# A change to a kernel

A Trainium2 kernel in Tile for eight cores. Each change is traced through the code before it is run; then its result is given, and at the end why.

## The inputs

From the reference program:

~~~python
D_MODEL = 1024
BATCH = 1
SEQ = 256
DEPTH = 1
CHUNK = 64
N_META = 16
CONV_CH = D_MODEL
CONV_WIDTH = 31
FOX_HEADS = 16
FOX_HEAD_DIM = 64
FOX_WIDTH = FOX_HEADS * FOX_HEAD_DIM
Q_BLOCK = 128
N_EXPERTS = 32
TOP_K = 4
D_EXPERT = D_MODEL
SWIGLU_ALPHA = 1.702
SWIGLU_LIMIT = 7.0
MOE_BLOCK = 256
RMS_EPS = 1e-5
LN_EPS = 1e-5
FORGET_BIAS_INIT = 3.0
OFF_GLU = 0
OFF_Q = OFF_GLU + 2 * CONV_CH
OFF_K = OFF_Q + FOX_WIDTH
OFF_V = OFF_K + FOX_WIDTH
OFF_F = OFF_V + FOX_WIDTH
OFF_GA = OFF_F + FOX_HEADS
OFF_GB = OFF_GA + D_MODEL
IN_COLS = OFF_GB + D_MODEL
kernel_name = 'hybrid_conv_fox_moe_streaming_block'
_drawn_inputs = setup_float32
def setup_float32(seed: int = 0) -> dict:
    key = jax.random.key(0)
    ks = jax.random.split(key, 24)
    f32 = jnp.float32
    nrm = lambda k, shape, s: jax.random.normal(k, shape, f32) * s
    b_in = nrm(ks[4], (DEPTH, IN_COLS), 0.02).at[:, OFF_F:OFF_GA].add(FORGET_BIAS_INIT)
    return {
        'x': nrm(ks[0], (BATCH, SEQ, D_MODEL), 1.0),
        'meta_tokens': nrm(ks[1], (N_META, D_MODEL), 1.0),
        'attn_norm_g': 1.0 + nrm(ks[2], (DEPTH, D_MODEL), 0.05),
        'w_in': nrm(ks[3], (DEPTH, D_MODEL, IN_COLS), D_MODEL ** -0.5),
        'b_in': b_in,
        'conv_w': nrm(ks[5], (DEPTH, CONV_WIDTH, CONV_CH), CONV_WIDTH ** -0.5),
        'conv_b': nrm(ks[6], (DEPTH, CONV_CH), 0.02),
        'conv_ln_g': 1.0 + nrm(ks[7], (DEPTH, CONV_CH), 0.05),
        'conv_ln_b': nrm(ks[8], (DEPTH, CONV_CH), 0.02),
        'w_conv_out': nrm(ks[9], (DEPTH, CONV_CH, D_MODEL), CONV_CH ** -0.5),
        'w_attn_out': nrm(ks[10], (DEPTH, FOX_WIDTH, D_MODEL), FOX_WIDTH ** -0.5),
        'w_mix_out': nrm(ks[11], (DEPTH, D_MODEL, D_MODEL), D_MODEL ** -0.5),
        'ffn_norm_g': 1.0 + nrm(ks[12], (DEPTH, D_MODEL), 0.05),
        'router_w': nrm(ks[13], (DEPTH, D_MODEL, N_EXPERTS), D_MODEL ** -0.5),
        'router_b': nrm(ks[14], (DEPTH, N_EXPERTS), 0.01),
        'w_gu': nrm(ks[15], (DEPTH, N_EXPERTS, D_MODEL, 2 * D_EXPERT), D_MODEL ** -0.5),
        'b_gu': nrm(ks[16], (DEPTH, N_EXPERTS, 2 * D_EXPERT), 0.01),
        'w_down': nrm(ks[17], (DEPTH, N_EXPERTS, D_EXPERT, D_MODEL), D_EXPERT ** -0.5),
        'b_down': nrm(ks[18], (DEPTH, N_EXPERTS, D_MODEL), 0.01),
        'final_norm_g': 1.0 + nrm(ks[19], (D_MODEL,), 0.05),
    }
def setup_float32(seed=0):
    import zlib
    import numpy as np
    out = dict(_drawn_inputs(seed))
    spreads = {}
    factors = {'b_gu': 8.0, 'b_down': 8.0}
    for name, (base, spread) in spreads.items():
        noise = np.random.default_rng([zlib.crc32(name.encode()), seed]).standard_normal(out[name].shape)
        drawn = base * np.exp(spread * noise) if base else spread * noise
        out[name] = __import__('jax').numpy.asarray(drawn.astype(out[name].dtype))
    for name, factor in factors.items():
        out[name] = (out[name] * factor).astype(out[name].dtype)
    return out
def setup_inputs():
    return {k: jnp.asarray(v).astype(jnp.bfloat16) for k, v in setup_float32(0).items()}
~~~

## The kernel

This version passes the check below. Parts that the changes do not touch are left out, as marked.

~~~python
import contextlib
import concourse.bass as bass
from concourse import mybir
BF = mybir.dt.bfloat16
F32 = mybir.dt.float32
OP = mybir.AluOpType
AF = mybir.ActivationFunctionType
AXL = mybir.AxisListType
GROUP = [list(range(8))]
AX = ("core_a", "core_b", "hbm")
CAP = 64
NE = 4
def input_shard_spec():
    return {
        "w_gu": (None, AX, None, None),
        "w_down": (None, AX, None, None),
        "b_gu": (None, AX, None),
        "b_down": (None, AX, None),
        "conv_w": (None, None, AX),
        "conv_b": (None, AX),
        "conv_ln_g": (None, AX),
        "conv_ln_b": (None, AX),
# ... lines 23 to 26 left out
def kernel(tc, ins, outs):
# ... lines 28 to 30 left out
    with es:
        const = es.enter_context(tc.tile_pool(name="const", bufs=1))
        wp = es.enter_context(tc.tile_pool(name="wp", bufs=8))
        sp_pid = nc.sync.partition_id()
        gp = nc.gpsimd
        mid = contextlib.ExitStack()
        early = mid.enter_context(tc.tile_pool(name="early", bufs=1))
        xt = early.tile([128, 2, 1024], BF, name="xt")
        mt = early.tile([16, 1024], BF, name="mt")
        weights = [[wp.tile([128, 8, 1024], BF, name="wt") for _ in range(3)]]
# ... lines 41 to 44 left out
        rowa = early.tile([39, 128], BF, name="rowa")
        rowb = early.tile([10, 128], BF, name="rowb")
# ... lines 47 to 50 left out
        wf = early.tile([128, 8, 2], BF, name="wf")
        bf2 = early.tile([2, 1], BF, name="bf2")
        wgrp = {}
        chain = []
        DEPTH = 4
        def sload(out, in_, throttle=True):
            d = nc.sync.dma_start(out=out, in_=in_)
            if throttle and len(chain) >= DEPTH:
                tc.add_manual_dep(d.ins, chain[-DEPTH].ins.name, mybir.DependencyInfo(mybir.DependencyClass.Sync, mybir.DependencyReason.DATA), reason="dma depth")
            chain.append(d)
        def wcols(name, off, throttle=True):
            w = early.tile([128, 8, 128], BF, name="w_" + name, tag="wg", bufs=5)
            for hf in range(2):
                sload(w[:, 4 * hf:4 * hf + 4, :], win[:, 4 * hf:4 * hf + 4, bass.ds(sp_pid * 128 + off, 128)], throttle)
            wgrp[name] = w
# ... lines 66 to 68 left out
        wcols("k", 3072, False)
        nc.sync.dma_start(out=wf[:], in_=win[:, :, bass.ds(sp_pid * 2 + 5120, 2)])
        nc.sync.dma_start(out=rowb[0:5, :], in_=b_in[0, 0:5120].rearrange("(g c) -> g c", c=1024)[:, bass.ds(sp_pid * 128, 128)])
        nc.sync.dma_start(out=rowb[5:7, :], in_=b_in[0, 5136:7184].rearrange("(g c) -> g c", c=1024)[:, bass.ds(sp_pid * 128, 128)])
        nc.sync.dma_start(out=bf2[:], in_=b_in[0, bass.ds(sp_pid * 2 + 5120, 2)].rearrange("(h o) -> h o", o=1))
        wcols("q", 2048)
        wcols("v", 4096)
        wco = const.tile([128, 8, 128], BF, name="wco")
        wao = const.tile([128, 8, 128], BF, name="wao")
        for w, nm in ((wco, "w_conv_out"), (wao, "w_attn_out")):
            for hf in range(2):
                sload(w[:, 4 * hf:4 * hf + 4, :], ins[nm][0].rearrange("(k p) c -> p k c", p=128)[:, 4 * hf:4 * hf + 4, :])
        wmix = const.tile([128, 1024], BF, name="wmix")
        sload(wmix[:], ins["w_mix_out"][0])
        wcols("ga", 5136)
        wcols("gb", 6160)
        smalls = []
        xo = const.tile([128, 256], BF, name="xo")
        for c in range(4):
            smalls.append((xo[32 * c:32 * c + 32, :], ins["x"][0].rearrange("(t r) n -> t r n", t=2)[:, bass.ds(sp_pid * 16, 16), c * 256:c * 256 + 256]))
        grow = const.tile([4, 2, 256], BF, name="grow")
        rw = const.tile([128, 8, 32], BF, name="rw")
        rbb = const.tile([32, 32], BF, name="rbb")
        bgg = const.tile([8, NE, 128], BF, name="bgg")
        bgu = const.tile([8, NE, 128], BF, name="bgu")
        bdn = const.tile([NE, 1024], BF, name="bdn")
        smalls.append((rw[:].rearrange("p (c h) e -> p c (h e)", h=2), ins["router_w"][0].rearrange("(c p h) e -> p c (h e)", c=4, h=2)))
        smalls.append((rbb[:], ins["router_b"][0].unsqueeze(0).to_broadcast([32, 32])))
        smalls.append((grow[:, 0, :], ins["ffn_norm_g"][0].rearrange("(c n) -> c n", c=4)))
        smalls.append((grow[:, 1, :], ins["final_norm_g"].rearrange("(c n) -> c n", c=4)))
        smalls.append((bgg[:], ins["b_gu"][0][:, 0:1024].rearrange("e (j p) -> j e p", p=128)))
        smalls.append((bgu[:], ins["b_gu"][0][:, 1024:2048].rearrange("e (j p) -> j e p", p=128)))
        smalls.append((bdn[:], ins["b_down"][0]))
        def wload(out, in_, throttle):
            sload(out, in_, throttle)
            if smalls and len(chain) % 2:
                o, i = smalls.pop(0)
                nc.sync.dma_start(out=o, in_=i)
        def load_expert(e, tiles, load, k0=0):
            for k in range(k0, 8):
                load(tiles[0][:, k, :], ins["w_gu"][0, e, k * 128:(k + 1) * 128, 0:1024])
            if e < NE - 1:
                for k in range(8):
                    load(tiles[1][:, k, :], ins["w_gu"][0, e, k * 128:(k + 1) * 128, 1024:2048])
            else:
                wuv = ins["w_gu"][0, e, :, 1024:2048].rearrange("(k p) c -> p k c", p=128)
                for q in range(4):
                    for hf in range(2):
# ... lines 117 to 123 left out
        for e in range(NE):
            if e > 0:
                weights.append([wp.tile([128, 8, 1024], BF, name="wt") for _ in range(3)])
            load_expert(e, weights[e], lambda o, i: wload(o, i, e < 3), 2 if e == 0 else 0)
        warm = const.tile([128, 2], F32, name="warm")
        nc.vector.memset(warm[:], 0.0)
        ident = const.tile([128, 128], BF, name="ident")
        gp.memset(ident[:], 1.0)
        gp.affine_select(out=ident[:], in_=ident[:], pattern=[[-1, 128]], compare_op=OP.is_equal, fill=0.0, base=0, channel_multiplier=1)
        onesf = const.tile([128, 128], F32, name="onesf")
        nc.vector.memset(onesf[:], 1.0)
        mhalf = const.tile([128, 3], F32, name="mhalf")
        nc.vector.memset(mhalf[:], -0.5)
        identf = const.tile([128, 128], F32, name="identf")
        gp.tensor_copy(identf[:], ident[:])
        cmask = const.tile([128, 128], BF, name="cmask")
        gp.memset(cmask[:], 0.0)
        gp.affine_select(out=cmask[:], in_=cmask[:], pattern=[[-1, 128]], compare_op=OP.is_ge, fill=-1.0e30, base=0, channel_multiplier=1)
        selh = early.tile([2, 2, 128], BF, name="selh")
        for h in range(2):
            gp.tensor_copy(selh[:, h, :], ident[0:2, h:h + 1].to_broadcast([2, 128]))
        lnw = const.tile([128, 1], BF, name="lnw")
        gp.memset(lnw[:], 1.0 / 1024)
        ones4 = early.tile([2, 272], F32, name="ones4")
        gp.memset(ones4[:], 1.0)
        for i, nm in enumerate(("conv_b", "conv_ln_g", "conv_ln_b")):
            gp.dma_start(out=rowb[7 + i:8 + i, :], in_=ins[nm][:, :])
        ps = mid.enter_context(tc.tile_pool(name="ps", bufs=2, space=bass.MemoryType.PSUM))
        BA, BB, BQ, BK, BV, BGA, BGB, CB, LG, LB = range(10)
        ET = mybir.EngineType
        order = tc.manual_schedule(engines={ET.PE, ET.Activation, ET.DVE})
        order.__enter__()
        V, A, T = nc.vector, nc.scalar, nc.tensor
        sqj = early.tile([128, 1024], BF, name="sqj")
        sqk = early.tile([128, 1024], BF, name="sqk", tag="dg")
        ssq = early.tile([128, 4], F32, name="ssq")
        gp.memset(ssq[:], 1.0)
        glu = early.tile([128, 286], BF, name="glu")
# ... lines 162 to 164 left out
        def spin(p, n):
            for _ in range(n):
                T.matmul(p[:, 0:256], ob16[:, 0:128], ob16, start=True, stop=True, skip_group_check=True)
        spin(ps.tile([128, 512], F32, name="acc"), 20)
        pra = ps.tile([128, 39], BF, name="tr")
        T.transpose(pra[:], rowa[:], ident[0:39, 0:39])
        cola = const.tile([128, 8], F32, name="cola")
        V.tensor_copy(cola[:], pra[:, 0:8])
        hcw = early.tile([128, 31], F32, name="hcw")
        V.tensor_scalar(out=hcw[:], in0=pra[:, 8:39], scalar1=0.5, scalar2=None, op0=OP.mult)
        diag = early.tile([128, 31, 128], BF, name="diag")
        def pool_diags(a, b):
            for w in range(a, b):
                gp.tensor_scalar(out=diag[:, w, :], in0=ident[:], scalar1=hcw[:, w:w + 1], scalar2=None, op0=OP.mult)
        pool_diags(0, 6)
        todo = list(range(11, 31))
        def diags(n):
            for _ in range(min(n, len(todo))):
                w = todo.pop(0)
                V.tensor_scalar(out=diag[:, w, :], in0=ident[:], scalar1=hcw[:, w:w + 1], scalar2=None, op0=OP.mult)
        xnT = early.tile([128, 8, 272], BF, name="xnT")
        for k in range(8):
            pt = ps.tile([128, 272], BF, name=("tr", "sc", "mm", "acc")[k % 4])
            ksl = slice(k * 128, (k + 1) * 128)
            T.transpose(pt[:, 0:16], mt[:, ksl], ident[0:16, 0:16])
            for t in range(2):
                T.transpose(pt[:, 16 + 128 * t:144 + 128 * t], xt[:, t, ksl], ident[:])
            if k % 2 == 0:
                V.tensor_scalar(out=xnT[:, k, :], in0=pt[:], scalar1=cola[:, k:k + 1], scalar2=None, op0=OP.mult)
# ... lines 194 to 196 left out
        V.scalar_tensor_tensor(out=sqk[:], in0=xt[:, 1, :], scalar=1.0 / 1024, in1=xt[:, 1, :], op0=OP.mult, op1=OP.mult, accum_out=ssq[:, 1:2])
        A.activation(sqj[:, 0:512], xt[:, 0, 0:512], AF.Square, scale=1.0 / 32, accum_out=ssq[:, 0:1])
        V.scalar_tensor_tensor(out=sqk[:, 0:512], in0=xt[:, 0, 512:1024], scalar=1.0 / 1024, in1=xt[:, 0, 512:1024], op0=OP.mult, op1=OP.mult, accum_out=ssq[:, 3:4])
        rst = early.tile([128, 3], F32, name="rst")
        V.tensor_scalar(out=ssq[:, 1:3], in0=ssq[:, 1:3], scalar1=1e-5, scalar2=None, op0=OP.add)
        gp.tensor_tensor(out=rst[:, 1:3], in0=ssq[:, 1:3], in1=mhalf[:, 0:2], op=OP.pow)
        V.tensor_scalar(out=ssq[:, 0:1], in0=ssq[:, 0:1], scalar1=ssq[:, 3:4], scalar2=1e-5, op0=OP.add, op1=OP.add)
        gp.tensor_tensor(out=rst[:, 0:1], in0=ssq[:, 0:1], in1=mhalf[:, 0:1], op=OP.pow)
        for w in range(6, 11):
            A.mul(diag[:, w, :], ident[:], hcw[:, w:w + 1])
        rbc = early.tile([128, 272], F32, name="rbc")
        def mm8(name, lo=0):
            w = wgrp[name]
            p = ps.tile([128, 272], F32, name="mm")
            for k in range(8):
                T.matmul(p[:, 0:272 - lo], w[:, k, :], xnT[:, k, lo:272], start=(k == 0), stop=(k == 7))
            return p
        def scaled(name, p, lo=0):
            o = early.tile([128, 272], F32, name="o_" + name, tag="o", bufs=3)
            V.tensor_tensor(out=o[:, 0:272 - lo], in0=p[:, 0:272 - lo], in1=rbc[:, lo:272], op=OP.mult)
            return o
        pb = mm8("b")
        pa = mm8("a")
        dgr = early.tile([128, 272], F32, name="dgr")
        diags(2)
        V.tensor_scalar(out=dgr[:, 144:272], in0=ident[:], scalar1=rst[:, 1:2], scalar2=None, op0=OP.mult)
        V.tensor_scalar(out=dgr[0:16, 0:16], in0=ident[0:16, 0:16], scalar1=rst[0:16, 2:3], scalar2=None, op0=OP.mult)
        diags(1)
        V.tensor_scalar(out=dgr[:, 16:144], in0=ident[:], scalar1=rst[:, 0:1], scalar2=None, op0=OP.mult)
        prb = ps.tile([128, 272], F32, name="tr")
        T.matmul(prb[:, 0:16], onesf[0:16, :], dgr[0:16, 0:16], start=True, stop=True)
        T.matmul(prb[:, 16:272], onesf[:], dgr[:, 16:272], start=True, stop=True)
        prow = ps.tile([128, 10], BF, name="tr")
        T.transpose(prow[:], rowb[:], ident[0:10, 0:10])
        pf = ps.tile([128, 272], F32, name="acc")
        for k in range(8):
            T.matmul(pf[0:2, :], wf[:, k, :], xnT[:, k, :], start=(k == 0), stop=(k == 7))
        A.copy(rbc[:], prb[:])
        diags(3)
        colv = const.tile([128, 10], F32, name="colv")
        V.tensor_copy(colv[:], prow[:])
        half = const.tile([128, 10], F32, name="half")
        V.tensor_scalar(out=half[:], in0=colv[:], scalar1=0.5, scalar2=None, op0=OP.mult)
        ob = scaled("b", pb)
        sgb = early.tile([128, 272], F32, name="sgb")
        A.activation(sgb[:], ob[:], AF.Tanh, bias=half[:, BB:BB + 1], scale=0.5)
        oa = scaled("a", pa)
        V.tensor_scalar(out=oa[:], in0=oa[:], scalar1=colv[:, BA:BA + 1], scalar2=None, op0=OP.add)
        V.scalar_tensor_tensor(out=glu[:, 14:286], in0=sgb[:], scalar=1.0, in1=oa[:], op0=OP.add, op1=OP.mult)
        pc = ps.tile([128, 256], F32, name="acc")
        diags(5)
        bff = early.tile([2, 1], F32, name="bff")
        gp.tensor_copy(bff[:], bf2[:])
        zf = early.tile([2, 272], F32, name="zf")
        V.tensor_tensor(out=zf[:], in0=pf[0:2, :], in1=rbc[0:2, :], op=OP.mult)
        V.tensor_scalar(out=zf[:], in0=zf[:], scalar1=bff[:], scalar2=None, op0=OP.add)
        za = early.tile([2, 272], F32, name="za")
# ... lines 254 to 258 left out
        V.tensor_scalar(out=zf[:], in0=zf[:], scalar1=0.0, scalar2=8.0, op0=OP.min, op1=OP.mult)
        A.activation(za[:], za[:], AF.Ln, bias=1.0)
        V.scalar_tensor_tensor(out=za[:], in0=za[:], scalar=8.0, in1=zf[:], op0=OP.mult, op1=OP.subtract)
        cum = zf
        V.tensor_tensor_scan(out=cum[:], data0=ones4[:], data1=za[:], initial=0.0, op0=OP.mult, op1=OP.add)
        ub = early.tile([128, 256], BF, name="ub")
        V.tensor_scalar(out=ub[:], in0=pc[:], scalar1=colv[:, CB:CB + 1], scalar2=None, op0=OP.add)
        usq = early.tile([128, 256], BF, name="usq")
        A.activation(usq[:], pc[:], AF.Square, bias=colv[:, CB:CB + 1])
        u = early.tile([128, 256], F32, name="u")
# ... lines 269 to 271 left out
        pst = ps.tile([128, 4], F32, name="tr")
# ... lines 273 to 276 left out
        stl = early.tile([128, 4], F32, name="stl")
        V.tensor_copy(stl[:], pst[:])
        stall = const.tile([128, 8, 4], F32, name="stall")
# ... lines 280 to 284 left out
        kT = early.tile([128, 272], BF, name="kT")
# ... lines 286 to 288 left out
        qT = early.tile([128, 256], BF, name="qT")
        V.tensor_scalar(out=qT[:], in0=oq[:, 0:256], scalar1=colv[:, BQ:BQ + 1], scalar2=None, op0=OP.add)
        chi = early.tile([2, 272], BF, name="chi")
        A.copy(chi[:], cum[:])
        clo = early.tile([2, 272], BF, name="clo")
        V.tensor_tensor(out=clo[:], in0=cum[:], in1=chi[:], op=OP.subtract)
        mx = early.tile([128, 4], F32, name="mx")
        sm = early.tile([128, 4], F32, name="sm")
        pT_A = early.tile([128, 2, 256], BF, name="pT_A")
        pT_M = early.tile([16, 2, 256], BF, name="pT_M")
        pT_B = early.tile([128, 2, 128], BF, name="pT_B")
        sps, prs = [], []
        def scores(i):
            qt, h = i // 2, i % 2
            nk = 144 + 128 * qt
            sp = ps.tile([128, 272], F32, name="sc")
# ... lines 305 to 311 left out
            p = early.tile([128, 272], BF, name="P%d" % i)
            A.activation(p[:, 0:nk], sp[:, 0:nk], AF.Exp, bias=mx[:, i:i + 1], scale=0.125, accum_out=sm[:, i:i + 1])
            prs.append(p)
        def normalise(i):
            nk = 144 + 128 * (i // 2)
            p = prs[i]
            V.reciprocal(sm[:, i:i + 1], sm[:, i:i + 1])
            V.tensor_scalar(out=p[:, 0:nk], in0=p[:, 0:nk], scalar1=sm[:, i:i + 1], scalar2=None, op0=OP.mult)
# ... lines 320 to 322 left out
        for i, (lo, n) in enumerate(((0, 16), (16, 128), (144, 128))):
            pv = ps.tile([128, 272], F32, name="mm")
            for k in range(8):
                T.matmul(pv[0:n, 0:128], xnT[:, k, lo:lo + n], wgrp["v"][:, k, :], start=(k == 0), stop=(k == 7))
            v = early.tile([128, 128], BF, name="v%d" % i)
            A.mul(v[0:n, :], pv[0:n, 0:128], rst[0:n, (2, 0, 1)[i]:(2, 0, 1)[i] + 1])
            vt.append(v)
        st = early.tile([128, 4], F32, name="st")
        V.reduce_sum(st[:], stall[:].rearrange("p r s -> p s r"), axis=AXL.X)
        msq = early.tile([128, 2], F32, name="msq")
        V.tensor_tensor(out=msq[:], in0=st[:, 0:2], in1=st[:, 0:2], op=OP.mult)
        V.tensor_tensor(out=msq[:], in0=st[:, 2:4], in1=msq[:], op=OP.subtract)
        rn = early.tile([128, 4], F32, name="rn")
        V.tensor_scalar(out=msq[:], in0=msq[:], scalar1=0.0, scalar2=1e-5, op0=OP.max, op1=OP.add)
        gp.tensor_tensor(out=rn[:, 0:2], in0=msq[:], in1=mhalf[:, 0:2], op=OP.pow)
        normalise(0)
        normalise(1)
        V.scalar_tensor_tensor(out=rn[:, 2:4], in0=st[:, 0:2], scalar=-1.0, in1=rn[:, 0:2], op0=OP.mult, op1=OP.mult)
        dg = early.tile([128, 4, 128], F32, name="dg")
# ... lines 342 to 345 left out
        tA = ps.tile([128, 2, 256], BF, name="tr")
        tM = ps.tile([16, 2, 256], BF, name="tr")
        tB = ps.tile([128, 2, 128], BF, name="mm")
        def ptrans(i):
            qt, h = i // 2, i % 2
            qs = slice(qt * 128, qt * 128 + 128)
            T.transpose(tM[:, h, qs], prs[i][:, 0:16], ident[:])
            T.transpose(tA[:, h, qs], prs[i][:, 16:144], ident[:])
            if qt == 1:
                T.transpose(tB[:, h, :], prs[i][:, 144:272], ident[:])
        ptrans(0)
        ptrans(1)
        plb = ps.tile([128, 2, 256], F32, name="acc")
# ... lines 359 to 361 left out
        V.tensor_tensor(out=u[:], in0=u[:], in1=plb[:, 0, :], op=OP.mult)
        V.tensor_tensor(out=u[:], in0=u[:], in1=plb[:, 1, :], op=OP.add)
        lth = early.tile([128, 256], F32, name="lth", tag="sgb")
        A.activation(lth[:], u[:], AF.Tanh, bias=half[:, LB:LB + 1], scale=half[:, LG:LG + 1])
        z = early.tile([128, 256], F32, name="z")
        V.tensor_scalar(out=z[:], in0=u[:], scalar1=colv[:, LG:LG + 1], scalar2=colv[:, LB:LB + 1], op0=OP.mult, op1=OP.add)
        sl = early.tile([128, 256], BF, name="sl")
        V.scalar_tensor_tensor(out=sl[:], in0=lth[:], scalar=1.0, in1=z[:], op0=OP.add, op1=OP.mult)
        sall = const.tile([128, 8, 256], BF, name="sall")
        aall = const.tile([128, 8, 256], BF, name="aall")
        def agc(dst, src, nm):
            with tc.collective(replica_groups=GROUP, shared_outs=[dst[:]], sems=1, stream=nm) as cc:
                (r,) = cc.sems
                n = cc.remote_dma_broadcast_einops(dst[:], src[:], remote_sem=r, repeat="R p f -> S p R f")
                cc.wait_inc(r, n, acquire=[dst[:]])
# ... lines 377 to 382 left out
        po = ps.tile([128, 256], F32, name="acc")
# ... lines 384 to 388 left out
        at = early.tile([128, 256], BF, name="at")
        V.tensor_scalar(out=at[:], in0=po[:], scalar1=colv[:, BV:BV + 1], scalar2=None, op0=OP.add)
        agc(aall, at, "a")
        tg = []
        for i, nm in enumerate(("ga", "gb")):
            og = scaled(nm, mm8(nm, lo=16), lo=16)
            g = const.tile([128, 256], F32, name="t" + nm)
# ... lines 396 to 400 left out
        late = mid.enter_context(tc.tile_pool(name="late", bufs=1, reuse_waits="tile"))
        ps = mid.enter_context(tc.tile_pool(name="ps2", bufs=1, space=bass.MemoryType.PSUM, reuse_waits="tile"))
        ut = late.tile([128, 128], BF, name="ut")
        gp.memset(ut[:], 1.0)
        gp.affine_select(out=ut[:], in_=ut[:], pattern=[[1, 128]], compare_op=OP.is_gt, fill=0.0, base=0, channel_multiplier=-1)
        ones = late.tile([128, 128], BF, name="ones")
        gp.memset(ones[:], 1.0)
        iota = late.tile([128, CAP], F32, name="iota")
        gp.iota(iota[:], pattern=[[1, CAP]], base=1, channel_multiplier=0, allow_small_or_imprecise_dtypes=True)
        b4 = late.tile([128, 4, 32], F32, name="b4")
        for c in range(1, 4):
            gp.tensor_tensor(out=b4[:, 0, :], in0=(identf[:, 0:32] if c == 1 else b4[:, 0, :]), in1=identf[:, 32 * c:32 * c + 32], op=OP.add)
        gp.tensor_copy(b4[:, 1:4, :], b4[:, 0:1, :].to_broadcast([128, 3, 32]))
        b4f = b4[:].rearrange("p a b -> p (a b)")
        sum32 = late.tile([128, 2, 32], BF, name="sum32")
        gp.memset(sum32[:], 0.0)
        for t in range(2):
            gp.tensor_tensor(out=sum32[:, t, 16 * t:16 * t + 16], in0=b4[:, 0, 0:16], in1=b4[:, 0, 16:32], op=OP.add)
        rwf = late.tile([128, 8, 32], F32, name="rwf")
        gp.tensor_copy(rwf[:], rw[:])
        selc = late.tile([4, 128], BF, name="selc")
        gp.memset(selc[:], 1.0)
        gp.affine_select(out=selc[:], in_=selc[:], pattern=[[1, 128]], compare_op=OP.is_ge, fill=0.0, base=0, channel_multiplier=-32)
        gp.affine_select(out=selc[:], in_=selc[:], pattern=[[-1, 128]], compare_op=OP.is_ge, fill=0.0, base=31, channel_multiplier=32)
        pA = ps.tile([128, 256], F32, name="b0")
        for k in range(8):
            nc.tensor.matmul(pA[:], wco[:, k, :], sall[:, k, :], start=(k == 0), stop=(k == 7))
        m1 = late.tile([128, 256], F32, name="m1", tag="g")
        nc.vector.scalar_tensor_tensor(out=m1[:], in0=tg[0][:], scalar=1.0, in1=pA[:], op0=OP.add, op1=OP.mult)
        pB = ps.tile([128, 256], F32, name="b1")
        for k in range(8):
            nc.tensor.matmul(pB[:], wao[:, k, :], aall[:, k, :], start=(k == 0), stop=(k == 7))
        m2 = late.tile([128, 256], F32, name="m2", tag="uu")
        nc.vector.scalar_tensor_tensor(out=m2[:], in0=tg[1][:], scalar=1.0, in1=pB[:], op0=OP.add, op1=OP.mult)
        mg = late.tile([128, 256], BF, name="mg")
        nc.vector.scalar_tensor_tensor(out=mg[:], in0=m1[:], scalar=0.5, in1=m2[:], op0=OP.mult, op1=OP.add)
        def a2a(dst, srcs, stream):
            with tc.collective(replica_groups=GROUP, shared_outs=[dst[:]], sems=1, stream=stream) as cc:
                (r,) = cc.sems
                n = 0
                for t in range(2):
                    n += cc.remote_dma_broadcast_einops(dst[:, t, :], srcs[t][:], remote_sem=r, rearrange="R (S p) n -> S (R p) n", sizes={"S": 8})
                cc.wait_inc(r, n, acquire=[dst[:]])
        def ag(dst, src, stream):
            with tc.collective(replica_groups=GROUP, shared_outs=[dst], sems=1, stream=stream) as cc:
                (r,) = cc.sems
                n = cc.remote_dma_broadcast_einops(dst, src, remote_sem=r, repeat="R (c t p) n -> S (R p) c t n", sizes={"t": 2, "p": 16})
                cc.wait_inc(r, n, acquire=[dst])
        def gather_sum(p, src):
            for t in range(2):
                for c in range(4):
                    nc.tensor.matmul(p[32 * c:32 * c + 32, :], sum32[:, t, :], src[:, t, c * 256:c * 256 + 256], start=False, stop=(t == 1), tile_position=(0, 32 * c), skip_group_check=True)
        def tok_rstd(src, tag):
            junk = late.tile([128, 256], BF, name="junk")
            sq = late.tile([128, 1], F32, name="sq" + tag)
            nc.scalar.activation(junk[:], src, AF.Square, scale=1.0 / 32, accum_out=sq[:])
            pr = ps.tile([128, 1], F32, name="b3")
            nc.tensor.matmul(pr[:], b4f, sq[:], start=True, stop=True)
            rs = late.tile([128, 1], F32, name="rs" + tag)
            nc.vector.tensor_scalar(out=sq[:], in0=pr[:], scalar1=1e-5, scalar2=None, op0=OP.add)
            gp.tensor_tensor(out=rs[:], in0=sq[:], in1=mhalf[:, 0:1], op=OP.pow)
            return rs
        mixps = []
        for t in range(2):
            mixp = late.tile([128, 1024], BF, name="mixp%d" % t)
            for hh in range(2):
                pm = ps.tile([128, 512], F32, name="b%d" % (4 + 2 * t + hh))
                nc.tensor.matmul(pm[:], mg[:, t * 128:t * 128 + 128], wmix[:, hh * 512:hh * 512 + 512], start=True, stop=True)
                if hh == 0:
                    nc.vector.tensor_scalar(out=mixp[:, 0:512], in0=pm[:], scalar1=0.5, scalar2=None, op0=OP.mult)
                else:
                    nc.scalar.mul(mixp[:, 512:1024], pm[:], 0.5)
            mixps.append(mixp)
        mixr = late.tile([128, 2, 1024], BF, name="mixr")
        a2a(mixr, mixps, "m")
        fng = late.tile([128, 2, 256], BF, name="fng")
        pfg = ps.tile([128, 2, 256], F32, name="b3")
        nc.tensor.matmul(pfg[:].rearrange("p a n -> p (a n)"), selc[:], grow[:].rearrange("c a n -> c (a n)"), start=True, stop=True)
        nc.scalar.copy(fng[:], pfg[:])
        fg = fng[:, 0, :]
        ph = ps.tile([128, 256], F32, name="b2")
        nc.tensor.matmul(ph[:], ident[:], xo[:], start=True, stop=False, skip_group_check=True)
        gather_sum(ph, mixr)
        rs = tok_rstd(ph[:], "h")
        h2f = late.tile([128, 256], F32, name="h2f")
        nc.vector.tensor_tensor(out=h2f[:], in0=ph[:], in1=fg, op=OP.mult)
        hn = late.tile([128, 256], BF, name="hn")
        nc.vector.tensor_scalar(out=hn[:], in0=h2f[:], scalar1=rs[:], scalar2=None, op0=OP.mult)
        hnall = late.tile([128, 4, 2, 256], BF, name="hnall")
        ag(hnall[:], hn[:], "h")
        h2 = late.tile([128, 256], F32, name="h2")
        nc.scalar.copy(h2[:], ph[:])
        pht = ps.tile([128, 2, 128], F32, name="b0")
        for hh in range(2):
            nc.tensor.transpose(pht[:, hh, :], h2f[:].rearrange("p (n h) -> p h n", h=2)[:, hh, :], identf[:])
        hT = late.tile([128, 2, 4, 32], F32, name="hT")
        nc.vector.tensor_copy(hT[:].rearrange("p a c b -> p (a c b)"), pht[:].rearrange("p a b -> p (a b)"))
        plg = ps.tile([32, 32], F32, name="b1")
        for hh in range(2):
            for c in range(4):
                nc.tensor.matmul(plg[:], hT[:, hh, c, :], rwf[:, c * 2 + hh, :], start=(hh + c == 0), stop=(hh == 1 and c == 3))
        lg = late.tile([32, 32], F32, name="lg")
        nc.vector.scalar_tensor_tensor(out=lg[:], in0=plg[:], scalar=rs[0:32, :], in1=rbb[:], op0=OP.mult, op1=OP.add)
        m8 = late.tile([32, 8], F32, name="m8")
        nc.vector.max(m8[:], lg[:])
        nm = late.tile([32, 1], F32, name="nm")
        nc.vector.tensor_scalar(out=nm[:], in0=m8[:, 0:1], scalar1=-1.0, scalar2=None, op0=OP.mult)
        ex = late.tile([32, 32], F32, name="ex")
        nc.scalar.activation(ex[:], lg[:], AF.Exp, bias=nm[:])
        gs = late.tile([32, 1], F32, name="gs")
        gt = late.tile([32, 32], F32, name="gt")
        nc.vector.scalar_tensor_tensor(out=gt[:], in0=lg[:], scalar=m8[:, 3:4], in1=ex[:], op0=OP.is_ge, op1=OP.mult, accum_out=gs[:])
        nc.vector.reciprocal(gs[:], gs[:])
        nc.vector.tensor_scalar(out=gt[:], in0=gt[:], scalar1=gs[:], scalar2=None, op0=OP.mult)
        gl = late.tile([128, 2, NE], F32, name="gl")
        with tc.collective(replica_groups=GROUP, shared_outs=[gl[:]], sems=1, stream="g") as cc:
# ... lines 517 to 521 left out
        mk = late.tile([128, 2, NE], BF, name="mk")
        V.tensor_scalar(out=mk[:], in0=gl[:], scalar1=0.0, scalar2=None, op0=OP.is_gt)
        pp = ps.tile([128, 3, NE], F32, name="b1")
        T.matmul(pp[:, 0, :], ut[:], mk[:, 0, :], start=True, stop=True)
        T.matmul(pp[:, 1, :], ut[:], mk[:, 1, :], start=True, stop=False)
        T.matmul(pp[:, 1, :], ones[:], mk[:, 0, :], start=False, stop=True)
        T.matmul(pp[:, 2, :], ones[:], mk[:, 0, :], start=True, stop=False)
        T.matmul(pp[:, 2, :], ones[:], mk[:, 1, :], start=False, stop=True)
        pos = late.tile([128, 2, NE], F32, name="pos")
        V.scalar_tensor_tensor(out=pos[:], in0=pp[:, 0:2, :], scalar=1.0, in1=mk[:], op0=OP.add, op1=OP.mult)
        glb = late.tile([128, 2, NE], BF, name="glb")
        gp.tensor_copy(glb[:], gl[:])
        gh = late.tile([128, 2, NE], F32, name="gh")
        gp.tensor_scalar(out=gh[:], in0=gl[:], scalar1=0.5, scalar2=None, op0=OP.mult)
        def bc(ap, n):
            return ap.unsqueeze(3).to_broadcast([128, 2, n, CAP])
        def one_hot(S, es, eng):
            n = len(es)
            eng.tensor_tensor(out=S[:], in0=iota[:].unsqueeze(1).unsqueeze(1).to_broadcast([128, 2, n, CAP]), in1=bc(pos[:, :, es[0]:es[0] + n], n), op=OP.is_equal)
        def gather(S, n, xe, banks):
            per = 2 if n > 1 else 8
            for kk in range(8 // per):
                pgx = ps.tile([128, per, n * CAP], F32, name=banks[kk])
                for j in range(per):
                    k = kk * per + j
                    for t in range(2):
                        T.matmul(pgx[:, j, :], hnall[:, k // 2, t, (k % 2) * 128:(k % 2) * 128 + 128], S[:, t].rearrange("p e c -> p (e c)"), start=(t == 0), stop=(t == 1))
                if kk % 2 == 0:
                    V.tensor_copy(xe[kk][:], pgx[:])
                else:
                    A.copy(xe[kk][:], pgx[:])
        def combine_matrix(GT, S, es, eng, bank, s0=0):
            n = len(es)
            G2 = late.tile([128, 2, n, 2, CAP], BF, name="G2")
            for d in range(2):
                eng.tensor_tensor(out=G2[:, :, :, d, :], in0=S[:, :, es[0] - s0:es[0] - s0 + n, :], in1=bc(gh[:, :, es[0]:es[0] + n], n), op=OP.mult)
            pgt = ps.tile([2 * CAP, 2, n, 128], BF, name=bank)
            for t in range(2):
                for i in range(n):
                    T.transpose(pgt[:, t, i, :], G2[:, t, i].rearrange("p d c -> p (d c)"), ident[:])
            A.copy(GT[:, :, 0:n, :], pgt[:])
        pbt = ps.tile([128, 2, NE, 8], BF, name="b0")
# ... lines 564 to 566 left out
        bT = late.tile([128, 2, NE, 8], F32, name="bT")
        A.copy(bT[:], pbt[:])
        S = late.tile([128, 2, NE, CAP], BF, name="S")
        one_hot(S, range(NE), V)
        xe = [late.tile([128, 2, NE * CAP], BF, name="xe%d" % kk) for kk in range(4)]
        gather(S, NE, xe, ["b4", "b5", "b6", "b7"])
        mcnt = late.tile([1, 1], F32, name="mcnt")
        V.reduce_max(mcnt[:], pp[0:1, 2, :], axis=AXL.X)
        over = late.tile([1, 1], mybir.dt.int32, name="over")
        V.tensor_scalar(out=over[:], in0=mcnt[:], scalar1=float(CAP), scalar2=None, op0=OP.is_gt)
        def spin_late(p, start):
            T.matmul(p, ones[:], hnall[:].rearrange("p c t n -> p (c t n)")[:, 0:384], start=start, stop=True, skip_group_check=True)
        def up_half(e, w, x, bank):
            p = ps.tile([128, 8, CAP], F32, name=bank)
            for k in range(8):
                for j in range(8):
                    T.matmul(p[:, j, :], w[:, k, j * 128:j * 128 + 128], x(k), start=(k == 0 and j == 0), stop=(k == 7), skip_group_check=True)
            return p
        def biased(p, gu, e, name):
            o = late.tile([128, 8, CAP], BF, name=name)
            V.tensor_tensor(out=o[:], in0=p[:], in1=bT[:, gu, e, :].unsqueeze(2).to_broadcast([128, 8, CAP]), op=OP.add)
            return o
        def act_gate(pg, e):
            g = biased(pg, 0, e, "g")
            V.tensor_scalar(out=g[:], in0=g[:], scalar1=7.0, scalar2=None, op0=OP.min)
            tt = late.tile([128, 8, CAP], BF, name="tt")
            A.activation(tt[:], g[:], AF.Tanh, scale=0.851)
            h = late.tile([128, 8, CAP], BF, name="h", bufs=2)
            V.scalar_tensor_tensor(out=h[:], in0=tt[:], scalar=1.0, in1=g[:], op0=OP.add, op1=OP.mult)
            return h
        def act_up(pu, h, e):
            uu = biased(pu, 1, e, "uu")
            V.tensor_scalar(out=uu[:], in0=uu[:], scalar1=7.0, scalar2=-7.0, op0=OP.min, op1=OP.max)
            act = late.tile([128, 8, CAP], BF, name="act", bufs=3)
            V.scalar_tensor_tensor(out=act[:], in0=uu[:], scalar=1.0, in1=h[:], op0=OP.add, op1=OP.mult)
            return act
        def down(pyc, act, wd, c, ks):
            for k in ks:
                d = k % 2
                T.matmul(pyc[CAP * d:CAP * d + CAP, :], act[:, k, :], wd[:, 2 * c + k // 4, (k % 4) * 256:(k % 4) * 256 + 256], start=(k < 2), stop=(k >= 6), skip_group_check=True)
        def down_all(act, wd, tag, banks):
            ys = []
            for hh in range(2):
                py = ps.tile([2 * CAP, 2, 256], F32, name=banks[hh])
                for c in range(2):
                    down(py[:, c, :], act, wd, 2 * hh + c, range(8))
                y = late.tile([2 * CAP, 512], BF, name="y%s%d" % (tag, hh))
                A.copy(y[:], py[:].rearrange("p a b -> p (a b)"))
                ys.append(y)
            return ys
        def xs(e):
            return lambda k: xe[k // 2][:, k % 2, e * CAP:e * CAP + CAP]
        def down_pair(act2, wd2, banks):
            ys = []
            for hh in range(2):
                py = ps.tile([2 * CAP, 2, 256], F32, name=banks[hh])
                for c in range(2):
                    for k in range(8):
                        for d in range(2):
                            T.matmul(py[CAP * d:CAP * d + CAP, c, :], act2[d][:, k, :], wd2[d][:, 2 * (2 * hh + c) + k // 4, (k % 4) * 256:(k % 4) * 256 + 256], start=(k == 0), stop=(k == 7), skip_group_check=True)
                y = late.tile([2 * CAP, 512], BF, name="yp%d" % hh)
                A.copy(y[:], py[:].rearrange("p a b -> p (a b)"))
                ys.append(y)
            return ys
        GT = late.tile([2 * CAP, 2, 2, 128], BF, name="GT")
        GP = late.tile([2 * CAP, 2, 128], BF, name="GP")
        accs = {}
        def combine(t, GTv, ys):
            for hh in range(2):
                T.matmul(accs[t, hh][:], GTv, ys[hh][:], start=False, stop=False, skip_group_check=True)
# ... lines 637 to 640 left out
        Gp = late.tile([128, 2, 2, CAP], BF, name="Gp")
        gp.tensor_tensor(out=Gp[:], in0=S[:, :, 0:2, :], in1=bc(gh[:, :, 0:2], 2), op=OP.mult)
        pgp = ps.tile([2 * CAP, 2, 128], BF, name="b7")
# ... lines 644 to 647 left out
        pgl = ps.tile([NE, 2, 128], BF, name="b7")
        for t in range(2):
            T.transpose(pgl[:, t, :], glb[:, t, :], ident[:])
        glT = late.tile([NE, 2, 128], BF, name="glT")
# ... lines 652 to 654 left out
        for t in range(2):
            for hh in range(2):
                accs[t, hh] = ps.tile([128, 512], F32, name=("b6", "b7", "b0", "b1")[2 * t + hh])
                T.matmul(accs[t, hh][:], glT[:, t, :], bdn[:, hh * 512:hh * 512 + 512], start=True, stop=False, skip_group_check=True)
        act2 = act_up(up_half(2, weights[2][1], xs(2), "b3"), h, 2)
        wx = [wp.tile([128, 8, 1024], BF, name="wt") for _ in range(3)]
        bx = [w[0:1].rearrange("p k c -> p (k c)") for w in (wco, wao)]
        pe = late.tile([128, 2, 1], F32, name="pe")
        ge = late.tile([128, 2, 1], F32, name="ge")
        Sx = late.tile([128, 2, CAP], BF, name="Sx")
        Gx = late.tile([128, 2, CAP], BF, name="Gx")
        GTx = late.tile([CAP, 2, 128], BF, name="GTx")
        xx = late.tile([128, 8, CAP], BF, name="xx")
        ax = late.tile([128, 8, CAP], BF, name="ax")
        gx = late.tile([CAP, 512], BF, name="gx", tag="g")
        tx = late.tile([CAP, 512], BF, name="tx", tag="tt")
        ux = late.tile([CAP, 512], BF, name="ux", tag="uu")
        yx = late.tile([CAP, 1024], BF, name="yx", tag="mixp0")
        bk = [ps.tile([128, 512], F32, name="b%d" % i) for i in (2, 4, 5)]
        flag = nc.values_load(over[0:1, 0:1], min_val=0, max_val=1)
        with tc.If(flag > 0):
            with tc.For_i(0, NE) as e:
# ... lines 677 to 684 left out
                with tc.For_i(0, 3):
# ... lines 686 to 713 left out
                    for t in range(2):
                        for hh in range(2):
                            T.matmul(accs[t, hh][:], GTx[:, t, :], yx[:, hh * 512:hh * 512 + 512], start=False, stop=False, skip_group_check=True)
        for t in range(2):
            combine(t, GP[:, t, :], yp)
        y2 = down_all(act2, weights[2][2], "2", ["b4", "b5"])
        for t in range(2):
            combine(t, GT[:, t, 0, :], y2)
        pg3 = up_half(3, weights[3][0], xs(3), "b2")
        e = NE - 1
        h3 = act_gate(pg3, e)
        act3 = late.tile([128, 8, CAP], BF, name="act", bufs=3)
        wu, x3 = weights[e][1], xs(e)
        sqv = late.tile([128, 2], F32, name="sqv")
        for q in range(4):
            pub = ps.tile([128, 512], F32, name=("b3", "b4", "b5", "b3")[q])
            pu = pub[:, 0:2 * CAP].rearrange("p (j n) -> p j n", j=2)
            for k in range(8):
                for j in range(2):
                    T.matmul(pu[:, j, :], wu[:, 2 * q + k // 4, (k % 4) * 256 + j * 128:(k % 4) * 256 + j * 128 + 128], x3(k), start=(k == 0 and j == 0), stop=(k == 7), skip_group_check=True)
                if k == 3:
                    spin_late(pub[:, 128:512], False)
            uq = late.tile([128, 2, CAP], BF, name="uq", bufs=2)
# ... lines 737 to 739 left out
            if q == 1:
                pz = ps.tile([128, 256], F32, name="b2")
                T.matmul(pz[:], identf[:], h2[:], start=True, stop=False, skip_group_check=True)
        def combine_chunk(c, y):
            mo = late.tile([128, 2, 256], BF, name="moep%d" % c)
            for t in range(2):
                av = accs[t, c // 2][:, (c % 2) * 256:(c % 2) * 256 + 256]
                T.matmul(av, GT[:, t, 1, :], y[:], start=False, stop=True, skip_group_check=True)
                if t == 0:
                    V.tensor_copy(mo[:, t, :], av)
                else:
                    A.copy(mo[:, t, :], av)
            return mo
        A.activation(sqv[:, 0:1], warm[:, 1:2], AF.Sqrt)
        ylast, moeps = None, []
        for c in range(4):
            py = ps.tile([2 * CAP, 256], F32, name="b%d" % (4 + c % 2))
# ... lines 757 to 760 left out
            if c == 0:
                pz2 = ps.tile([128, 256], F32, name="b3")
                T.matmul(pz2[:], identf[:], h2[:], start=True, stop=False, skip_group_check=True)
            ylast = late.tile([2 * CAP, 256], BF, name="ysl%d" % c)
            A.copy(ylast[:], py[:])
        parts = ((0, 3), (3, 4))
        moer = [late.tile([128, c1 - c0, 2, 256], BF, name="moer%d" % i, tag=("mixr", "hT")[i]) for i, (c0, c1) in enumerate(parts)]
        yall = [late.tile([128, c1 - c0, 2, 129], F32, name="yall%d" % i, tag=("hnall", "S")[i]) for i, (c0, c1) in enumerate(parts)]
        ysq = late.tile([128, 129], F32, name="ysq")
        acc = ysq[:, 128:129]
        yo = ysq[:].bitcast(BF)[:, 0:256]
        def exchange(i):
            c0, c1 = parts[i]
            with tc.collective(replica_groups=GROUP, shared_outs=[moer[i][:]], sems=1, stream="m2%d" % i) as cc:
                (r,) = cc.sems
                n = 0
                for c in range(c0, c1):
                    n += cc.remote_dma_broadcast_einops(moer[i][:, c - c0], moeps[c][:], remote_sem=r, rearrange="R (S p) t n -> S (R p) t n", sizes={"S": 8})
                cc.wait_inc(r, n, acquire=[moer[i][:]])
        def finish(i):
            c0, c1 = parts[i]
            for p in (pz, pz2):
                for t in range(2):
                    for c in range(c0, c1):
                        T.matmul(p[32 * c:32 * c + 32, :], sum32[:, t, :], moer[i][:, c - c0, t, :], start=False, stop=(t == 1), tile_position=(0, 32 * c), skip_group_check=True)
            rows = slice(32 * c0, 32 * c1)
            V.tensor_tensor(out=yo[rows, :], in0=pz[rows, :], in1=fng[rows, 1, :], op=OP.mult)
            junk = late.tile([128, 256], BF, name="junk")
            A.activation(junk[rows, :], pz2[rows, :], AF.Square, scale=1.0 / 32, accum_out=acc[rows, :])
            ag(yall[i][:], ysq[rows, :], "y%d" % i)
# ... lines 791 to 797 left out
        V.tensor_scalar(out=sqv[:], in0=sqv[:], scalar1=1e-5, scalar2=None, op0=OP.add)
        rsv = late.tile([128, 2], F32, name="rsv")
        for t in range(2):
            A.activation(rsv[:, t:t + 1], ssq[1][:, t], AF.Sqrt, bias=sqv[:, t:t + 1])
        yt = [late.tile([128, 1024], BF, name="yt%d" % t, tag="mixp%d" % t) for t in range(2)]
# ... lines 803 to 813 left out
~~~

## The check

Each version is built for the chip and then run in the instruction-level simulator with its race detector on. The run must end, and the outputs must be finite and agree with the reference within bounds. A version can fail by a data race, a semaphore race, a deadlock, NaN or inf, wrong values, a read of memory that it has not written, or a refusal by the build. The simulator fills memory that was never written with NaN and refuses most reads of bytes that still belong to an earlier tile. Tile gives a tile its slot at its first write; tiles of one tag take their slots in the order in which the code first writes them, while other ready work may be reordered; a deadlock over slots is found when the kernel is built. The race detector takes semaphore waits and drains, with what follows from them, as order. Queue order serves between TensorE's matmuls and transposes, except in the row-tile case below; on another engine it does not order a compute instruction's write after an earlier compute instruction's read, whatever the distance. It also counts as data races, when nothing orders them, two engines on one PSUM bank and 32-partition quadrant, reads included; two matmuls from different row tiles of one tiling mode into one bank and quadrant; and two Pool instructions in which different Q7 cores both read or both write the same 16 partitions, the cores being counted from each operand's start partition. A wait on an engine's compute instruction covers its earlier compute instructions. Most reads of SBUF or PSUM bytes last written under another tensor's name are refused, padding included.

## Change 1, to the kernel above

~~~diff
--- before.py
+++ after.py
@@ -84,15 +84,13 @@
         wcols("gb", 6160)
         smalls = []
         xo = const.tile([128, 256], BF, name="xo")
-        for c in range(4):
-            smalls.append((xo[32 * c:32 * c + 32, :], ins["x"][0].rearrange("(t r) n -> t r n", t=2)[:, bass.ds(sp_pid * 16, 16), c * 256:c * 256 + 256]))
         grow = const.tile([4, 2, 256], BF, name="grow")
         rw = const.tile([128, 8, 32], BF, name="rw")
         rbb = const.tile([32, 32], BF, name="rbb")
         bgg = const.tile([8, NE, 128], BF, name="bgg")
         bgu = const.tile([8, NE, 128], BF, name="bgu")
         bdn = const.tile([NE, 1024], BF, name="bdn")
-        smalls.append((rw[:].rearrange("p (c h) e -> p c (h e)", h=2), ins["router_w"][0].rearrange("(c p h) e -> p c (h e)", c=4, h=2)))
+        smalls.append((rw[:].rearrange("p j e -> p (j e)"), ins["router_w"][0].rearrange("(p j) e -> p (j e)", j=8)))
         smalls.append((rbb[:], ins["router_b"][0].unsqueeze(0).to_broadcast([32, 32])))
         smalls.append((grow[:, 0, :], ins["ffn_norm_g"][0].rearrange("(c n) -> c n", c=4)))
         smalls.append((grow[:, 1, :], ins["final_norm_g"].rearrange("(c n) -> c n", c=4)))
@@ -139,6 +137,9 @@
         cmask = const.tile([128, 128], BF, name="cmask")
         gp.memset(cmask[:], 0.0)
         gp.affine_select(out=cmask[:], in_=cmask[:], pattern=[[-1, 128]], compare_op=OP.is_ge, fill=-1.0e30, base=0, channel_multiplier=1)
+        dv_pid = nc.vector.partition_id()
+        selx = early.tile([128, 2, 32], BF, name="selx")
+        gp.memset(selx[:], 0.0)
         selh = early.tile([2, 2, 128], BF, name="selh")
         for h in range(2):
             gp.tensor_copy(selh[:, h, :], ident[0:2, h:h + 1].to_broadcast([2, 128]))
@@ -194,6 +195,8 @@
             else:
                 A.mul(xnT[:, k, :], pt[:], cola[:, k:k + 1])
         A.activation(sqj[0:16, :], mt[:], AF.Square, scale=1.0 / 32, accum_out=ssq[0:16, 2:3])
+        for t in range(2):
+            V.tensor_copy(selx[:, t, 16 * t:16 * t + 16], ident[:, bass.ds(dv_pid * 16, 16)])
         V.scalar_tensor_tensor(out=sqk[:], in0=xt[:, 1, :], scalar=1.0 / 1024, in1=xt[:, 1, :], op0=OP.mult, op1=OP.mult, accum_out=ssq[:, 1:2])
         A.activation(sqj[:, 0:512], xt[:, 0, 0:512], AF.Square, scale=1.0 / 32, accum_out=ssq[:, 0:1])
         V.scalar_tensor_tensor(out=sqk[:, 0:512], in0=xt[:, 0, 512:1024], scalar=1.0 / 1024, in1=xt[:, 0, 512:1024], op0=OP.mult, op1=OP.mult, accum_out=ssq[:, 3:4])
@@ -217,6 +220,10 @@
             return o
         pb = mm8("b")
         pa = mm8("a")
+        pxo = ps.tile([128, 256], F32, name="sc")
+        for t in range(2):
+            for c in range(4):
+                T.matmul(pxo[32 * c:32 * c + 32, :], selx[:, t, :], xt[:, t, c * 256:c * 256 + 256], start=(t == 0), stop=(t == 1), tile_position=(0, 32 * c), skip_group_check=True)
         dgr = early.tile([128, 272], F32, name="dgr")
         diags(2)
         V.tensor_scalar(out=dgr[:, 144:272], in0=ident[:], scalar1=rst[:, 1:2], scalar2=None, op0=OP.mult)
@@ -240,6 +247,7 @@
         ob = scaled("b", pb)
         sgb = early.tile([128, 272], F32, name="sgb")
         A.activation(sgb[:], ob[:], AF.Tanh, bias=half[:, BB:BB + 1], scale=0.5)
+        A.copy(xo[:], pxo[:])
         oa = scaled("a", pa)
         V.tensor_scalar(out=oa[:], in0=oa[:], scalar1=colv[:, BA:BA + 1], scalar2=None, op0=OP.add)
         V.scalar_tensor_tensor(out=glu[:, 14:286], in0=sgb[:], scalar=1.0, in1=oa[:], op0=OP.add, op1=OP.mult)
@@ -417,7 +425,10 @@
         for t in range(2):
             gp.tensor_tensor(out=sum32[:, t, 16 * t:16 * t + 16], in0=b4[:, 0, 0:16], in1=b4[:, 0, 16:32], op=OP.add)
         rwf = late.tile([128, 8, 32], F32, name="rwf")
-        gp.tensor_copy(rwf[:], rw[:])
+        selr = late.tile([128, 4, 128], BF, name="selr", tag="G2")
+        gp.memset(selr[:], 0.0)
+        for m in range(4):
+            gp.tensor_copy(selr[:, m, :].rearrange("p (i q) -> p i q", q=4)[:, :, m], b4[:, 0, :])
         selc = late.tile([4, 128], BF, name="selc")
         gp.memset(selc[:], 1.0)
         gp.affine_select(out=selc[:], in_=selc[:], pattern=[[1, 128]], compare_op=OP.is_ge, fill=0.0, base=0, channel_multiplier=-32)
@@ -478,6 +489,11 @@
         nc.tensor.matmul(pfg[:].rearrange("p a n -> p (a n)"), selc[:], grow[:].rearrange("c a n -> c (a n)"), start=True, stop=True)
         nc.scalar.copy(fng[:], pfg[:])
         fg = fng[:, 0, :]
+        prw = ps.tile([128, 4, 64], F32, name="b6")
+        for c in range(4):
+            for m in range(4):
+                nc.tensor.matmul(prw[:, c, :], selr[32 * c:32 * c + 32, m, :], rw[32 * c:32 * c + 32, 2 * m:2 * m + 2, :].rearrange("p h e -> p (h e)"), start=(m == 0), stop=(m == 3), tile_position=(32 * c, 0), skip_group_check=True)
+        nc.scalar.copy(rwf[:].rearrange("p (c h) e -> p c (h e)", h=2), prw[:])
         ph = ps.tile([128, 256], F32, name="b2")
         nc.tensor.matmul(ph[:], ident[:], xo[:], start=True, stop=False, skip_group_check=True)
         gather_sum(ph, mixr)
@@ -519,6 +535,9 @@
             cc.wait_inc(r, n, acquire=[gl[:]])
         order = tc.manual_schedule(engines={ET.PE, ET.Activation, ET.DVE})
         order.__enter__()
+        idle = ps.tile([128, 512], F32, name="b2")
+        for _ in range(14):
+            T.matmul(idle[:], ones[:], wmix[:, 0:512], start=True, stop=True, skip_group_check=True)
         mk = late.tile([128, 2, NE], BF, name="mk")
         V.tensor_scalar(out=mk[:], in0=gl[:], scalar1=0.0, scalar2=None, op0=OP.is_gt)
         pp = ps.tile([128, 3, NE], F32, name="b1")
@@ -731,7 +750,7 @@
             for k in range(8):
                 for j in range(2):
                     T.matmul(pu[:, j, :], wu[:, 2 * q + k // 4, (k % 4) * 256 + j * 128:(k % 4) * 256 + j * 128 + 128], x3(k), start=(k == 0 and j == 0), stop=(k == 7), skip_group_check=True)
-                if k == 3:
+                if 1 <= k <= 3:
                     spin_late(pub[:, 128:512], False)
             uq = late.tile([128, 2, CAP], BF, name="uq", bufs=2)
             V.tensor_tensor(out=uq[:], in0=pu, in1=bT[:, 1, e, 2 * q:2 * q + 2].unsqueeze(2).to_broadcast([128, 2, CAP]), op=OP.add)
~~~

### Trace

1. Hunks, in order.
- Four x loads into `xo` leave `smalls`; `rw` is loaded as `(p j)` rows, so its layout changes.
- `dv_pid` and `selx` [128,2,32] BF (128 bytes) with a Pool memset.
- Two `V.tensor_copy` into `selx` with a register offset into `ident`.
- `pxo` in tag `sc`, eight matmuls.
- `A.copy(xo[:], pxo[:])`.
- `rwf` loses its Pool copy; `selr` [128,4,128] BF is added in tag `G2`, with a memset and four Pool copies.
- `prw` [128,4,64] F32 in bank `b6`, sixteen matmuls, and an ACT copy into `rwf`.
- `idle` in `b2`, fourteen matmuls.
- `spin_late` runs at k = 1, 2, 3 instead of 3.

2. `smalls` and `rw`. Does a shorter list leave a load unissued? `wload` pops an entry on odd chain lengths; seven entries remain where eleven were issued before, so the list still drains. The `rw` destination is `p (j e)`, 256 elements per partition, and the source row is 8p + j, also 256 contiguous elements. Shapes agree, and all of `rw` is written under its own name.

3. `selx`. Who writes it, and are the values right? The memset covers all 64 columns. Then t=0 writes columns 0..15 and t=1 writes columns 16..31 of its own half, from `ident[:, 16*pid : 16*pid+16]`. Pid 7 reads columns 112..127, within 128. Memset (Pool) before copy (DVE) is a tile dependency, which Tile turns into a wait. Column 16t+r selects row 16*pid+r of `xt[:, t]`, which is the token that the removed load fetched with `(t r) n`. This closes.

4. `pxo`. For c = 0..3, K is 128 and M is 32, position (0, 32c). All eight matmuls use the same row tile; outputs lie in quadrants 0, 1, 2 and 3. Does a start clear another's sum? The t=0 matmul for c=1 clears only quadrant 1, by the zero region of bank × quadrants; t=1 adds where its bits are set. All 128 partitions are written before `A.copy` reads. The tile has 256 F32 columns, 1 KiB, one bank.

5. Tag `sc` has two slots. `pt` for k=1 and k=5 use them, then `pxo`, then the `scores` tiles. The slot that `pxo` takes is the one of k=1, evacuated by an ACT `mul` or a DVE op during the xnT loop, long before in the code. `pxo` is released by `A.copy(xo...)`, which comes in code order before the score tiles. No cycle follows. The body of `scores` is partly left out, but the placement of the calls after `sgb` is visible from the definition's position.

6. `xo` now comes from ACT and is read by `ph`'s identity matmul. The product of a bf16 value with 1.0 is exact and the copy returns bf16, so the values equal the removed load.

7. `selr` in tag `G2`. Size is 4*128*2 = 1024 bytes; `G2` with n=2 is 2*2*2*64*2 = 1024 bytes, so the slot does not grow at that n. `G2` writes come later than the `prw` matmuls that read `selr`, and its two `d` trips write the whole tile. The Pool copies write `p (i q)` with q = m, so column 4i+m takes `b4[:,0,i]`, 1 where p mod 32 = i. Each Pool instruction covers all partitions from 0, so each core touches the same 16 in every one.

8. Router mapping. `rw[32c+i, 2m+h]` is row 8(32c+i)+2m+h = 256c + 2(4i+m) + h. The matmul puts it at `prw` partition 4i+m, column block c, h. The old form was row 256c + 2p + h at partition p. With p = 4i+m they match. Values are exact: one nonzero term per sum.

9. `prw` on the PE. The line is `nc.tensor.matmul(prw[:, c, :], selr[32 * c:32 * c + 32, m, :], rw[32 * c:32 * c + 32, ...], ..., tile_position=(32 * c, 0), ...)`. K is 32 and M is 128. So c=0 runs in row tile 0, c=1 in row tile 32, c=2 in 64, c=3 in 96, all in one tiling mode (32 rows, 128 columns).

10. Where do they write? `prw` is 4*64*4 = 1024 bytes, one tile in bank `b6`. Trip c=0 writes bytes 0..255 of the bank, c=1 bytes 256..511, c=2 512..767, c=3 768..1023. Each output spans partitions 0..127, so every one touches all four quadrants. The columns are disjoint, but bank and quadrants are the same.

11. Is there an order between c=0, m=3 and c=1, m=0? Both are TensorE instructions with nothing of another engine between them; the only reader, `nc.scalar.copy(rwf...)`, follows all sixteen. No semaphore wait separates them. The Trainium skill's PSUM page says that different row tiles cannot access one PSUM bank at the same time and that software must order them; measured, two such writes into one bank × quadrant raise the collision error. Queue order, which serves within a row tile, is explicitly not enough across row tiles. The same holds for c=1 to c=2 and c=2 to c=3: three unordered boundaries. The suspicion stands.

12. Could the `start` flags alone spoil values? c=1, m=0 clears the bank's bits, but in program order group c=0 is already complete and its data is not cleared. So the defect is the conflict, not accumulation.

13. `b6` before `prw` held `pm` for t=1, hh=0, evacuated by a DVE op into `mixp1`; Tile orders that reader before the new tile.

14. `idle`: 512 F32 columns fill `b2`, with `ones` and `wmix` written earlier. The former tenant `ph` is read by ACT and DVE before release. Nothing reads `idle`; all are full-array matmuls in one row tile.

15. `spin_late`: columns 128..511 of `pub`. The k=0, j=0 start clears the bank's bits, so k=1 overwrites and k=2, 3 add; `pu` uses columns 0..127 only. Nothing printed reads the spun columns.

16. Weighing. The only fault found is step 11, present on every schedule because no wait can separate consecutive PE matmuls there. The earlier additions (`selx`, `pxo`, `xo`) close. The forecast is that the race detector reports two row tiles writing one bank and quadrant in `prw`.

Verdict before the run: it fails with a data race (chance of passing: 5 in 100).

### Result

The version failed with a data race.

~~~text
concourse.bass_interp.WorkerRaceCondition: Worker process crashed during simulation: 1 (exit code 1), 4 (exit code 1), 6 (exit code 1), 7 (exit code 1), 8 (exit code 1)
Worker 1 raised bass_rust.PsumBankConflict: PSUM bank conflict (core 0): PE WRITE(b6_833) and the earlier PE WRITE(b6_833) both use PSUM bank 4, partitions 0-31, and nothing orders them: the earlier instruction is PE instruction #457 and engine PE is only synchronized with PE instructions through #447. PSUM collision: two Tensor Engine matmuls from different row tiles (stationary operands at SBUF partitions 0 and 32, tiling mode 32x128) write the same PSUM bank quadrant (partitions 0-127 and 0-127) without ordering. The PE array runs different row tiles of one tiling mode concurrently; on trn2 [cut]
Prior Instruction I-837 :  PE Matmult out=[dt.float32@b6_833_set:[[256, 128], [1, 64]]] in=[dt.bfloat16@rw_156_set+192:[[256, 32], [1, 64]], dt.bfloat16@selr_774_set+384:[[512, 32], [1, 128]]] start_tensor_calc=False stop_tensor_calc=True tile_size=(32, 128) tile_position=(0, 0) ldweights=False  layer=timed_kernel
Current Instruction I-838 :  PE Matmult out=[dt.float32@b6_833_set+64:[[256, 128], [1, 64]]] in=[dt.bfloat16@rw_156_set+8192:[[256, 32], [1, 64]], dt.bfloat16@selr_774_set+16384:[[512, 32], [1, 128]]] start_tensor_calc=True stop_tensor_calc=False tile_size=(32, 128) tile_position=(32, 0) ldweights=False  layer=timed_kernel
Prior Instruction Traceback:
File "kernel.py", line 495, in kernel
nc.tensor.matmul(prw[:, c, :], selr[32 * c:32 * c + 32, m, :], rw[32 * c:32 * c + 32, 2 * m:2 * m + 2, :].rearrange("p h e -> p (h e)"), start=(m == 0), stop=(m == 3), tile_position=(32 * c, 0), skip_group_check=True)
~~~

## Trying a fix

Step 11 found this: I-837 is c=0, m=3 (`rw` +192, `selr` +384), I-838 is c=1, m=0, row tiles 0 and 32, both in `b6`, PSUM bank 4; the text after trn2 is cut. Each row tile needs its own bank; `b4` to `b7` hold only evacuated `pm` tiles.

~~~diff
--- before.py
+++ after.py
@@ -490,9 +490,9 @@
         nc.scalar.copy(fng[:], pfg[:])
         fg = fng[:, 0, :]
-        prw = ps.tile([128, 4, 64], F32, name="b6")
         for c in range(4):
+            prw = ps.tile([128, 64], F32, name="b%d" % (4 + c))
             for m in range(4):
-                nc.tensor.matmul(prw[:, c, :], selr[32 * c:32 * c + 32, m, :], rw[32 * c:32 * c + 32, 2 * m:2 * m + 2, :].rearrange("p h e -> p (h e)"), start=(m == 0), stop=(m == 3), tile_position=(32 * c, 0), skip_group_check=True)
-        nc.scalar.copy(rwf[:].rearrange("p (c h) e -> p c (h e)", h=2), prw[:])
+                nc.tensor.matmul(prw[:], selr[32 * c:32 * c + 32, m, :], rw[32 * c:32 * c + 32, 2 * m:2 * m + 2, :].rearrange("p h e -> p (h e)"), start=(m == 0), stop=(m == 3), tile_position=(32 * c, 0), skip_group_check=True)
+            nc.scalar.copy(rwf[:, 2 * c:2 * c + 2, :].rearrange("p h e -> p (h e)"), prw[:])
         ph = ps.tile([128, 256], F32, name="b2")
         nc.tensor.matmul(ph[:], ident[:], xo[:], start=True, stop=False, skip_group_check=True)
~~~

Row tiles 0, 32, 64 and 96 now write `b4`, `b5`, `b6` and `b7`, so no two share a bank; within one tile queue order serves. Four copies of 64 columns fill all 256 columns of `rwf` in the same layout. The tags already exist, each with one slot, so no PSUM is added; `pm` comes before and `gather` after, both ordered by readers. What remains is a later fault in `idle` or the extra `spin_late` calls that the first error hid. Chance of passing: 89 in 100.

The patched version passed the check.

The run confirms that four banks for the row tiles remove the conflict, and that nothing later in the patched version fails the check; it was not run on a chip. The patch cures the fault and adds no order between the row tiles. Separate banks are one cure and not the only one: a wait between the row tiles would also keep two of them from writing one bank and quadrant at once. It gives up no part of the change: one ACT copy becomes four, and three more banks are held for a while. No other place needs mending.

## Why change 1 failed

Two matmuls from different row tiles of one tiling mode may not write one PSUM bank and quadrant without a wait or an explicit drain between them, even in disjoint columns: the conflict is by bank and quadrant. The check's text above and the Trainium skill's PSUM page both say it. Before the change `rwf` was a Pool copy of `rw`, with no matmul at all.

A chip would be exposed too: the PSUM page measured error 1004 for such writes at 4 or more fp32 columns per matmul, and these have 64. This kernel on a chip: not run.

The trace in hindsight. The forecast was right. Steps 9 to 11 decided it, and they hold; the pair reported is the first of the three boundaries that step 11 lists.

Step 5 holds whichever slot `pxo` takes: the k=1 and k=5 tiles fill the two `sc` slots, and both are evacuated earlier in the code. It leaned on the partly unprinted `scores`, and step 7 on `G2` users partly left out.

The patched version keeps `pxo` in tag `sc` and `selr` in tag `G2`, which settles those doubts for the simulator.

To carry over. When matmuls are packed by row tile (different `tile_position` rows), check that no two row tiles of one tiling mode write one PSUM bank and 32-partition quadrant without a wait or an explicit drain between them: disjoint columns of the bank and TensorE queue order do not separate them.
